# A change to a kernel

A Trainium2 kernel in raw Bass. Each change is traced through the code before it is run; then its result is given, and at the end why.

## The inputs

From the reference program:

~~~python
D_MODEL = 2048
BATCH = 1
SEQ = 512
DEPTH = 1
DEC_BATCH = 8
DEC_SEQ = 1
PAST_LEN = 2048
PAGE_SIZE = 128
D_ATT = D_MODEL // 2
D_LRU = D_MODEL - D_ATT
HEAD_DIM = 128
N_ATT_HEADS = D_ATT // HEAD_DIM
N_LRU_BLOCKS = 8
LRU_BLOCK = D_LRU // N_LRU_BLOCKS
CONV_W = 4
LRU_C = 8.0
D_FF = 4 * D_MODEL
Q_BLOCK = 128
D_IN_COLS = 3 * D_ATT + N_ATT_HEADS + 2 * D_LRU
EPS = 1e-6
NEG_INF = -1e30
kernel_name = 'hymba_rglru_fox_decode_step'
~~~

The reference program's inputs, by name, type and shape:

~~~text
x_prompt: float32 [1, 512, 2048]
x_sample: float32 [8, 1, 2048]
cache_k: float32 [1, 160, 128, 8, 128]
cache_v: float32 [1, 160, 128, 8, 128]
cache_logf: float32 [1, 160, 128, 8]
state_conv: float32 [1, 8, 3, 1024]
state_h: float32 [1, 8, 1024]
page_table: int32 [8, 16]
g_mix: float32 [1, 2048]
w_in: float32 [1, 2048, 5128]
b_f: float32 [1, 8]
w_conv: float32 [1, 4, 1024]
b_conv: float32 [1, 1024]
w_gate_a: float32 [1, 8, 128, 128]
b_gate_a: float32 [1, 1024]
w_gate_x: float32 [1, 8, 128, 128]
b_gate_x: float32 [1, 1024]
lru_lambda: float32 [1, 1024]
g_att_out: float32 [1, 1024]
g_lru_out: float32 [1, 1024]
w_out: float32 [1, 2048, 2048]
g_ffn: float32 [1, 2048]
w_up: float32 [1, 2048, 8192]
w_down: float32 [1, 8192, 2048]
g_final: float32 [2048]
~~~

## The kernel

This version passes the check below. Parts that the changes do not touch are left out, as marked.

~~~python
from contextlib import ExitStack
import concourse.bass as bass
from concourse import mybir
F32 = mybir.dt.float32
F32R = mybir.dt.float32r
I32 = mybir.dt.int32
U32 = mybir.dt.uint32
ALU = mybir.AluOpType
ACT = mybir.ActivationFunctionType
AX = mybir.AxisListType
RED = bass.bass_isa.ReduceOp
P = 128
# ... lines 13 to 15 left out
def hymba_step(nc, x_prompt, x_sample, cache_k, cache_v, cache_logf, state_conv, state_h, page_table,
# ... lines 17 to 20 left out
    SEQ, D = x_prompt.shape[1], x_prompt.shape[2]
    NB = x_sample.shape[0]
    T = SEQ + NB
    HT = T // 2
    HB = SEQ - HT
    KD = D // P
    NH, HD = cache_k.shape[3], cache_k.shape[4]
    DA = NH * HD
    NL = (D - DA) // P
    NPG = page_table.shape[1]
    FF = w_up.shape[2]
    CW = w_conv.shape[1]
    TT = SEQ // P
# ... lines 34 to 38 left out
    NHH = NH // 2
    VQ = P // NHH
# ... lines 41 to 48 left out
    U_Q, U_L = 1, 1 + NH
# ... lines 50 to 56 left out
    OPS = UPS + DOWNS
    SLOT = tuple(i % 3 for i in range(UPS)) + (2, 0, 1, 2, 1, 0, 1, 2)
# ... lines 59 to 69 left out
    xT_spill = nc.dram_tensor("xT_spill", [P, KD, T], F32, kind="Internal").ap()
    with ExitStack() as ctx:
        def sb(name, shape, dt=F32, scope=ctx):
            return scope.enter_context(nc.sbuf_tensor(name, shape, dt))
# ... lines 74 to 79 stand in the diff
        sb("WH0_ring", [P, 1024], scope=tmp_scope)
        TMP0 = sb("TMP0", [P, 1024], scope=tmp_scope)
        sb("W_ring", [P, 3 * 1024], scope=tmp_scope)
        TMP1 = sb("TMP1", [P, 1024], scope=tmp_scope)
        TMP = [TMP0, TMP1]
# ... lines 85 to 91 stand in the diff
        XH = sb("XH", [P, KD, T], F32R, x_scope)
        XLF = sb("XLF", [P, KD, T], scope=tmp_scope)
        tmp_scope.close()
        XL = sb("XL", [P, KD, T], F32R, x_scope)
# ... lines 96 to 102 stand in the diff
        CNEG = sb("CNEG", [P, NL], scope=loop_scope)
        H0 = sb("H0", [P, NL, NB], scope=loop_scope)
        CST = sb("CST", [P, NL, NB * (CW - 1)], scope=loop_scope)
        XT = sb("XT", [P, TT, D], scope=first_scope)
# ... lines 107 to 129 left out
        first_scope.close()
        KR = sb("KR", [P, NKS, NH * HD], scope=mix_scope)
        VR = sb("VR", [P, NVS, NH * HD], scope=mix_scope)
        PP = sb("PP", [P, NH, NPG], scope=mix_scope)
        VOS = sb("VOS", [P, 2, HD], scope=mix_scope)
# ... lines 135 to 141 stand in the diff
        ktok = qcur[:, :].rearrange("p (j d) -> p j d", j=TT)
# ... lines 143 to 148 stand in the diff
        SC = sb("SC", [P, NH, NPG], scope=mix_scope)
        SHF = sb("SHF", [P, NH, NPG], scope=mix_scope)
        KS = sb("KS", [P, NH, NB], scope=mix_scope)
        VS = sb("VS", [P, NH, NB], scope=mix_scope)
        MX = sb("MX", [P, NH, NB], scope=mix_scope)
        M8 = sb("M8", [P, NH], scope=mix_scope)
        MALL = sb("MALL", [P, NH], scope=mix_scope)
        MR = sb("MR", [NH, 1], scope=mix_scope)
        MD = sb("MD", [NH, NH], scope=mix_scope)
# ... lines 158 to 166 left out
        SSL, SSA, RSL, RSA, NMEAN, TA, TB = (kr[:, n * T:(n + 1) * T] for n in range(7))
# ... lines 168 to 199 left out
        tile_out = [sem(f"tile_out{s}") for s in range(2)]
        consts_ready, table_in, xs_in = sem("consts_ready"), sem("table_in"), sem("xs_in")
# ... lines 202 to 207 left out
        spilled = sem("spilled")
# ... lines 209 to 218 left out
        cum_ps, suf_ps, cum_ready = sem("cum_ps"), sem("suf_ps"), sem("cum_ready")
        logf_out, pgt_in = sem("logf_out"), sem("pgt_in")
        qcol_ready, qb_ps, qb_ready = sem("qcol_ready"), sem("qb_ps"), sem("qb_ready")
        k_full = [sem(f"k_full{s}") for s in range(NKS)]
        v_full = [sem(f"v_full{s}") for s in range(NVS)]
        vo_clear, vo_saved, vo_cols = sem("vo_clear"), sem("vo_saved"), sem("vo_cols")
        k_scored, v_used = sem("k_scored"), sem("v_used")
        dve_prod = sem("dve_prod")
        qdf_ready, s_done, nm_ready, exp_done = sem("qdf_ready"), sem("s_done"), sem("nm_ready"), sem("exp_done")
# ... lines 228 to 253 left out
        def at(n, half):
            return n % 2, n // 2 + half
        def out_of_banks(t):
            return [(tile_out[0], (t + 1) // 2), (tile_out[1], t // 2)]
# ... lines 258 to 260 left out
        def one(i):
            return bass.ds(i, 1)
# ... lines 263 to 285 left out
        def slot_free(c, i):
            if isinstance(c, int) and c == 0 and i < UPS + 3:
                return tile_done, T_F + (3, 3, 4)[i - UPS]
            prev = max(n for n in range(i - OPS, i) if SLOT[n % OPS] == SLOT[i])
# ... lines 290 to 317 left out
        def _(sp):
# ... lines 319 to 347 left out
            sp.dma_start(xT_spill, A[:, :, :]).then_inc(spilled, 16)
# ... lines 349 to 361 left out
            sp.wait_ge(cum_ready, 3)
# ... lines 363 to 368 left out
            def step(i, head, prev, nxt, older=True):
# ... lines 370 to 372 left out
                for q in range(4):
# ... lines 374 to 380 left out
                    if head and q == 1:
                        if prev:
                            sp.wait_ge(gates_ps, i)
                        sp.dma_start(GW[:, 0, :], w_gate_a[0, one(i), :, :].rearrange("a p c -> p (a c)")).then_inc(gw_full, 16)
                        sp.dma_start(GW[:, 1, :], w_gate_x[0, one(i), :, :].rearrange("a p c -> p (a c)")).then_inc(gw_full, 16)
# ... lines 386 to 475 left out
            sp.wait_ge(k_out, NH * 16)
            sp.wait_ge(v_out, NH * 16)
        @block.gpsimd
# ... lines 479 to 487 stand in the diff
            pool.wait_ge(x_t, KD)
            pool.wait_ge(xs_t, 1)
            pool.wait_ge(ss0_ready, 1)
            pool.affine_select(out=low[:, :], in_=ones[:, :], compare_op=ALU.is_gt, fill=0.0, base=0,
                               pattern=[[-1, P]], channel_multiplier=1).then_inc(masks_ready, 1)
            pool.affine_select(out=tri[:, :], in_=ones[:, :], compare_op=ALU.is_ge, fill=0.0, base=0,
# ... lines 494 to 496 left out
            pool.affine_select(out=later_v, in_=low[:, :].rearrange("p (b n) -> p b n", b=NB), compare_op=ALU.is_gt,
                               fill=0.0, base=NPG, pattern=[[NPG, NB], [0, NPG]], channel_multiplier=-1)\
# ... lines 499 to 504 left out
            def load_keys(i, b):
                g = pool.value_load(PGT[0:1, one(i * NPG + b)], min_val=0, max_val=cache_k.shape[1] - 1)
                pool.dma_start(KR[:, b % NKS, :], k_pages[one(g), :, :].rearrange("a p f -> p (a f)")).then_inc(k_full[b % NKS], 16)
            def square_sum(n):
# ... lines 509 to 511 left out
                dst, w = (SSL, T) if n < NH else (SSA, SEQ)
                pool.tensor_tensor(dst[:, 0:w], dst[:, 0:w], NSQ[n % 2][:, 0:w], ALU.add).then_inc(nsq_used, 1)
# ... lines 514 to 532 left out
            pool.wait_ge(cum_ready, 3)
# ... lines 534 to 543 left out
            def accumulate(n, j0=0):
                with pool.Fori(j0, KD // 2 if n or j0 else KD // 2 - 2) as j:
                    for s in range(2):
# ... lines 547 to 549 left out
                        pool.tensor_tensor(ACC[:, :], ACC[:, :], SQ[:, s, :], ALU.add).then_inc(acc_used, 1)
# ... lines 551 to 565 left out
        def _(act):
            def split_hi(n, half, tiles=None, peeled=False):
# ... lines 568 to 571 left out
                nc.scalar.activation(WH[slot][:, :], RAW[:, slot, :], ACT.Copy).then_inc(hi_done, 1)
# ... lines 573 to 583 left out
            def head_square(n):
# ... lines 585 to 588 left out
                nc.scalar.activation(NSQ[n % 2][:, 0:w], A[:, k, 0:w], ACT.Square).then_inc(nsq_ready, 1)
            def lru_out(u):
                for m in range(2):
# ... lines 592 to 597 left out
                    nc.scalar.activation(A[:, k, :].rearrange("p (c t) -> p c t", c=2), pair_view(slot), ACT.Copy)\
                        .then_inc(tile_out[slot], 1)
# ... lines 600 to 616 left out
            nc.scalar.activation(PRM[:, :], PS[:, 7, 0:P], ACT.Copy).then_inc(table_ready, 1)
# ... lines 618 to 626 left out
            nc.scalar.activation(RS0[:, SEQ:T], PS[:, 6, KD * NB:(KD + 1) * NB], ACT.Copy).then_inc(rs0_ready, 1)
            split_hi(1, 0, peeled=True)
            for k in range(KD):
                act.wait_ge(xn_ready, k + 1)
                nc.scalar.activation(XH[:, k, :], XN0[:, k % 2, :], ACT.Copy).then_inc(xh_ready, 1)
            def query_out(n, half, k):
                slot = tile_wait(n, half)
                nc.scalar.activation(A[:, one(k), :].rearrange("p a (c t) -> p (a c) t", c=2),
                                     pair_view(slot), ACT.Copy).then_inc(tile_out[slot], 1)
            split_hi(U_Q + 1, 0)
            act.wait_ge(spilled, 16)
# ... lines 638 to 646 left out
            for g in range(2):
                act.wait_ge(past_t, g + 1)
                nc.scalar.activation(LT[:, 4 * g:4 * g + 4, :], PS[:, 4 + g, :], ACT.Copy).then_inc(past_ready, 1)
            split_hi(U_L - 1, 0)
            query_out(U_L - 2, 0, NH - 2)
            for g in range(2):
                act.wait_ge(suf_ps, g + 1)
                nc.scalar.activation(SUF[:, 4 * g:4 * g + 4, :, :], PS[:, 4 + g, :].rearrange("p (h b n) -> p h b n", h=4, b=NB),
                                     ACT.Copy).then_inc(cum_ready, 1)
            act.wait_ge(cum_ps, 1)
            nc.scalar.activation(FT[:, :, :], PS[:, 6, 0:TT * NH].rearrange("p (j h) -> p j h", j=TT), ACT.Copy,
# ... lines 658 to 663 stand in the diff
                ba, bx = PRM[:, one(R_BA + h)], PRM[:, one(R_BX + h)]
                nc.scalar.activation(PR[:, 0:SEQ], PS[:, 4, :], ACT.Sigmoid, bias=ba)
                nc.scalar.activation(PR[:, SEQ:T], PS[:, 6, 0:NB], ACT.Sigmoid, bias=ba)
                nc.scalar.activation(PR[:, T:T + SEQ], PS[:, 5, :], ACT.Sigmoid, bias=bx)
# ... lines 668 to 670 left out
                nc.scalar.activation(PT[:, 0:T], PR[:, 0:T], ACT.Tanh, scale=CPOS[:, one(h)])
                nc.scalar.activation(PR[:, 0:T], PR[:, 0:T], ACT.Exp, scale=CNEG[:, one(h)]).then_inc(decay_done, 1)
                between()
                act.wait_ge(ratio_ready, h + 1)
                nc.scalar.activation(PT[:, 0:T], PT[:, 0:T], ACT.Sqrt).then_inc(root_done, 1)
# ... lines 676 to 686 left out
            def transposed(h):
                for n, (c0, c1, bank) in enumerate(((0, 512, 4), (512, 896, 5), (896, 1280, 6))):
                    act.wait_ge(pt_ps, 3 * h + n + 1)
                    nc.scalar.activation(PT[:, c0:c1], PS[:, bank, 0:c1 - c0], ACT.Copy).then_inc(pt_ready, 1)
# ... lines 691 to 694 left out
            def values_out(h):
                act.wait_ge(v_used, NPG * (h + 1))
                nc.scalar.activation(VOS[:, :, :], VO.rearrange("p (a d) -> p a d", a=2), ACT.Copy).then_inc(vo_saved, 1)
            def values_in_place(h):
                act.wait_ge(vo_cols, h + 1)
                nc.scalar.activation(PVS[:, :, h] if isinstance(h, int) else PVS[:, :, one(h)].rearrange("p h a -> p (h a)"),
                                     VO_COLS, ACT.Copy).then_inc(pvs_ready, 1)
            def rows_out(full, dst, samples, i):
                nc.scalar.activation(dst[:, 0:HT], PS[:, 2 * full, 0:HT], ACT.Copy)
                nc.scalar.activation(dst[:, HT:SEQ], PS[:, 2 * full + 1, 0:HB], ACT.Copy)
                nc.scalar.activation(samples[:, one(i), :].rearrange("p a b -> p (a b)"), PS[:, 2 * full + 1, HB:HT], ACT.Copy)\
                    .then_inc(tile_out[full], 1)
            def step(i, head, prev, older=True, final=False):
                def broadcast_query():
                    if head:
                        act.wait_ge(qb_ps, i + 1)
# ... lines 711 to 722 left out
                if head:
                    slot = tile_wait(U_L, 2 * i)
# ... lines 725 to 729 left out
                if head:
                    if prev:
                        act.wait_ge(s_done, i)
# ... lines 733 to 739 left out
                if head:
                    rows_out(tile_wait(U_L + 1, 2 * i), vT, VS, i)
# ... lines 742 to 744 left out
                if head:
                    slot = tile_wait(U_L + 2, 2 * i)
# ... lines 747 to 751 left out
                    nc.scalar.activation(XW[:, W3 + SEQ:].rearrange("p (b j) -> p b j", j=CW)[:, :, W3],
                                         PS[:, 2 * slot + 1, HB:HT], ACT.Copy).then_inc(tile_out[slot], 1)
# ... lines 754 to 769 left out
                    slot = tile_wait(U_L + 3, 2 * i)
                    nc.scalar.activation(PT[:, T:2 * T].rearrange("p (a t) -> p a t", a=2), pair_view(slot),
                                         ACT.Gelu_apprx_tanh).then_inc(tile_out[slot], 1)
# ... lines 773 to 821 left out
            nc.scalar.activation(XH[:, 0:NH, SEQ:T], MG, ACT.Copy).then_inc(sample_hi, 1)
# ... lines 823 to 827 left out
            nc.scalar.activation(VROW.rearrange("p (a n) -> p a n", a=2), PS[0:NB, 6:8, :], ACT.Copy).then_inc(tail_ready, 1)
            lru_out(7)
            out_hi(9)
            def square_out(k):
                act.wait_ge(a_final, k + 1)
                act.wait_ge(acc_used, KD + k + 1)
                nc.scalar.activation(SQ[:, k % 2, :], A[:, k, :], ACT.Square).then_inc(acc_sq, 1)
# ... lines 835 to 837 left out
            for u in range(CH):
                if u < CH - 1:
                    out_hi(CH + u + 2)
                for a in (2 * u, 2 * u + 1):
                    act.wait_ge(x_final, a + 1)
                    act.wait_ge(acc_used, a + 1)
                    nc.scalar.activation(SQ[:, a % 2, :], A[:, OUT_ORDER[a], :], ACT.Square).then_inc(acc_sq, 1)
# ... lines 845 to 849 left out
            def ring_hi(c, i):
# ... lines 851 to 856 left out
                nc.scalar.activation(RING_H[SLOT[i]], RB[b], ACT.Copy).then_inc(f_hi, 1)
            def squares(n, sl):
# ... lines 859 to 861 left out
                nc.scalar.activation(HH[:, n, sl], hf[:, n, sl], ACT.Copy).then_inc(h_ready, 1)
# ... lines 863 to 879 left out
            def up_pair(c, j):
# ... lines 881 to 886 left out
                nc.scalar.activation(hf[:, 2 * j + 1, half[0]], PS[:, 0, 0:HT], ACT.Copy).then_inc(c_first, 1)
# ... lines 888 to 896 left out
            def down(c, first=False):
                if not first:
                    hidden_21(c, 1)
                for d in range(DOWNS - 1):
# ... lines 901 to 903 left out
                    if first and d == 4:
                        act.wait_ge(t_raw, 3)
                        nc.scalar.activation(XH[:, 0:KB, HT:T], XLF[:, 0:KB, HT:T], ACT.Copy).then_inc(t_hi, 1)
                ring_hi(c + 1, 1)
            def combined_hi(g):
                act.wait_ge(t_raw, g + 1)
                ks = slice(4 * g, 4 * g + 4)
                for n, s in enumerate((1.0, -1.0, -1.0)):
                    nc.scalar.activation(TH[n][:, ks, :], TF[n][:, ks, :], ACT.Copy, scale=s).then_inc(t_hi, 1)
            for n in range(CF):
# ... lines 914 to 918 left out
                nc.scalar.activation(hf[:, n, :].rearrange("p (a t) -> p a t", a=2), pair_view(slot), ACT.Relu).then_inc(tile_out[slot], 1)
# ... lines 920 to 934 left out
            def ys_rows(k):
                bank = 6 + k % 4 // 2
                act.wait_ge(y_t, k + 4)
                nc.scalar.activation(YS[:, k * P:(k + 2) * P], PS[0:NB, bank, 0:2 * P], ACT.Copy).then_inc(ys_ready[bank - 6], 1)
# ... lines 939 to 959 left out
            for j in range(2):
                nc.scalar.activation(YT[:, j, :], YT[:, j, :], ACT.Copy, scale=RK[:, j:j + 1]).then_inc(y_scaled[0], 1)
            nc.scalar.activation(YS[:, :], YS[:, :], ACT.Copy, scale=RK[0:NB, TT:TT + 1]).then_inc(y_scaled[0], 1)
        @block.vector
        def _(dve):
# ... lines 965 to 982 left out
            def inverse_root(g, y, m, banks, tiles):
                dve.wait_ge(root_ready, g)
                V.tensor_scalar(m.rearrange("p (a t) -> p a t", a=2), PS[:, banks:banks + 2, 0:HT], 1.0 / (P * tiles), EPS,
                                ALU.mult, ALU.add).then_inc(ms_read, 1)
                return inverse(y, m)
            def head_lo(k):
                dve.wait_ge(xh_ready, KD + (k + NH) % KD + 1)
                w = T if k >= NH else SEQ
                V.scalar_tensor_tensor(XL[:, k, 0:w], A[:, k, 0:w], PRM[:, R_GATT + k:R_GATT + k + 1],
                                       XH[:, k, 0:w].bitcast(F32), ALU.mult, ALU.subtract).then_inc(xl_ready, 1)
# ... lines 993 to 1002 left out
            V.tensor_scalar(MS0[:, :], MS0[:, :], 1.0 / D, EPS, ALU.mult, ALU.add).then_inc(ms0_ready, 1)
# ... lines 1004 to 1008 left out
            V.tensor_scalar(DGS[:, :], ident[0:NB, 0:NB], RK0[0:NB, TT:TT + 1], None, ALU.mult).then_inc(dg_ready, 1)
# ... lines 1010 to 1014 left out
            for k in range(0, KD, 2):
# ... lines 1016 to 1022 left out
                for n in (k, k + 1):
                    dve.wait_ge(xh_ready, n + 1)
                    V.tensor_tensor(XL[:, n, :], XN0[:, n % 2, :], XH[:, n, :].bitcast(F32), ALU.subtract).then_inc(xl_ready, 1)
# ... lines 1026 to 1029 left out
            V.tensor_scalar(YH[:, :].rearrange("p (a t) -> p a t", a=2), pair_view(slot)[0:NH], BF[:, 0:1], None, ALU.add)\
                .then_inc(tile_out[slot], 1)
# ... lines 1032 to 1055 left out
            V.scalar_tensor_tensor(LS[:, :, :], YF[:, :, :], 0.0, Z2[:, :, :], ALU.min, ALU.subtract).then_inc(logf_ready, 1)
# ... lines 1057 to 1062 left out
                .then_inc(state_ready, 1)
            dve.wait_ge(gather_in, 32)
            V.tensor_reduce(TOT[:, :], LG[:, :, :].rearrange("p k h -> p h k"), AX.X, ALU.add)
            dve.drain()
# ... lines 1067 to 1072 stand in the diff
                    split_lo(U_Q + 3 + s, j)
            dve.wait_ge(cum_ready, 3)
            V.memset(XW[:, 0:CW - 1], 0.0)
            def score(i, pages):
                for b in pages:
                    dve.wait_ge(k_full[b % NKS], 16 * (NPG // NKS * i + b // NKS + 1))
                    V.tensor_tensor(KR[:, b % NKS, :], KR[:, b % NKS, :], QB[:, :], ALU.mult).then_inc(dve_prod, 1)
                    dve.wait_ge(dve_prod, NPG * i + b + 1)
                    V.tensor_reduce(SC[:, :, b], KR[:, b % NKS, :].rearrange("p (h d) -> p h d", h=NH), AX.X, ALU.add)\
                        .then_inc(k_scored, 1)
            def denominators(h):
# ... lines 1084 to 1090 stand in the diff
                dve.wait_ge(decay_done, h + 1)
                V.tensor_tensor(U, R, R, ALU.mult)
                dve.drain()
                V.scalar_tensor_tensor(TH, U, 1.0, TH, ALU.add, ALU.mult).then_inc(ratio_ready, 1)
                meanwhile()
# ... lines 1096 to 1107 stand in the diff
            def conv(i):
                V.tensor_copy(XW[:, CW - 1 + SEQ:].rearrange("p (b j) -> p b j", j=CW)[:, :, 0:CW - 1],
                              CST[:, one(i), :].rearrange("p a (b j) -> p (a b) j", b=NB))
                dve.drain()
                dve.wait_ge(tile_out[1], at(U_L + 2, 2 * i)[1] + 1)
                tails = XW[:, CW - 1 + SEQ:].rearrange("p (b j) -> p b j", j=CW)
                for j in range(CW):
                    w = PRM[:, one(R_CONV + j * NL + i)]
                    for dst, src in ((XC[:, 0:SEQ], XW[:, j:j + SEQ]), (XC[:, SEQ:T], tails[:, :, j])):
# ... lines 1117 to 1124 left out
            def maximum(h):
# ... lines 1126 to 1128 left out
                V.tensor_scalar(MD[:, :], ident[0:NH, 0:NH], MR[:, 0:1], None, ALU.mult).then_inc(md_ready, 1)
            def shift(h, top, first=False):
                if not first:
                    dve.wait_ge(pp_ready, h)
                V.tensor_copy(MX[:, :, h] if isinstance(h, int) else MX[:, :, one(h)].rearrange("p h a -> p (h a)"), top)
                V.tensor_tensor(SHF[:, :, :], SC[:, :, :], top.unsqueeze(2).to_broadcast([P, NH, NPG]), ALU.subtract)\
                    .then_inc(shifted, 1)
            def step(i, head, prev, first=False, final=False):
# ... lines 1137 to 1155 stand in the diff
                if head:
                    score(i, range(2, 4))
                    split_lo(U_L + 2, 2 * i)
                if prev:
# ... lines 1160 to 1162 left out
                if prev:
# ... lines 1164 to 1176 left out
                if head:
# ... lines 1178 to 1183 left out
                    split_lo(U_L + 4, 2 * i)
                    if not prev:
                        score(i, range(12, 14))
                if head and not final:
                    last_scores(i)
            def last_scores(i):
                score(i, range(14, NPG))
                dve.drain()
# ... lines 1192 to 1200 stand in the diff
                dve.wait_ge(s_done, h + 1)
                for t in range(TT):
                    bank, c = S_AT[t]
                    V.tensor_reduce(NM[:, t:t + 1], PS[:, bank, c:c + (t + 1) * P], AX.X, ALU.max, negate=True)
# ... lines 1205 to 1218 left out
            step(NH - 1, True, True, final=True)
            prod, lfd, SN, DR, MM = mrg[0:5]
            E1, E2 = mrg[5:7]
            tmp = mrg[7]
            def heads_between():
                for k in range(NH + 4, KD - 1):
                    head_lo(k)
# ... lines 1226 to 1234 stand in the diff
            dve.wait_ge(mall_ready, 1)
            shift(NB - 1, MALL[:, :])
            denominators(NB - 1)
            normalized(NH - 1)
            split_lo(U_O + 3, 0)
            V.tensor_copy(QS, A[:, 0:NH, SEQ:T]).then_inc(queries_saved, 1)
# ... lines 1241 to 1264 left out
            V.tensor_tensor(E2, SN, MM, ALU.subtract).then_inc(merge_sub, 1)
# ... lines 1266 to 1279 left out
            V.tensor_tensor(MG, prod, PRM[:, R_GATT:R_GATT + NH].unsqueeze(2).to_broadcast([P, NH, NB]), ALU.mult).then_inc(merged, 1)
            V.tensor_tensor(MQ, prod, prod, ALU.mult)
            dve.drain()
            V.tensor_reduce(SSA[:, SEQ:T], MQ.rearrange("p h b -> p b h"), AX.X, ALU.add).then_inc(sample_ss, 1)
# ... lines 1284 to 1286 left out
            V.tensor_tensor(XL[:, 0:NH, SEQ:T], MG, XH[:, 0:NH, SEQ:T].bitcast(F32), ALU.subtract).then_inc(sample_lo, 1)
            def scaled(*tiles):
                for a in tiles:
                    k = OUT_ORDER[a]
                    slot, w = at(U_O + a, 0)
                    dve.wait_ge(tile_out[slot], w + 1)
                    V.tensor_tensor(A[:, k, :], A[:, k, :], RSL, ALU.mult)
                dve.drain()
                for a in tiles:
                    k = OUT_ORDER[a]
                    dve.wait_ge(xr_full[a % NXR], 16 * (a // NXR + 1))
                    V.tensor_tensor(A[:, k, :], A[:, k, :], XR[a % NXR], ALU.add).then_inc(xr_used, 1)
            def add_heads(u):
                for m, tmp_t in enumerate((TA, TB)):
                    slot = tile_wait(U_O + KD + 2 * u + m, 0)
                    V.tensor_tensor(tmp_t.rearrange("p (c t) -> p c t", c=2), pair_view(slot), RSA.rearrange("p (c t) -> p c t", c=2),
                                    ALU.mult).then_inc(tile_out[slot], 1)
                    dve.drain()
                    k = out_tile(u, m)
                    V.tensor_tensor(A[:, k, :], A[:, k, :], tmp_t, ALU.add).then_inc(x_final, 1)
            def ffn_lo(a):
                k = OUT_ORDER[a]
                dve.wait_ge(xh_ready, 2 * KD + a + 1)
                V.scalar_tensor_tensor(XL[:, k, :], A[:, k, :], PRM[:, R_GFFN + k:R_GFFN + k + 1], XH[:, k, :].bitcast(F32),
                                       ALU.mult, ALU.subtract).then_inc(xl_ready, 1)
# ... lines 1312 to 1325 left out
            def ring_lo(c, i):
                dve.wait_ge(f_hi, op_count(c, i) + 1)
                V.tensor_tensor(RING_L[SLOT[i]], RB[op_block(i)], RING_H[SLOT[i]].bitcast(F32), ALU.subtract).then_inc(f_lo, 1)
            def hidden_lo(c, n, sl, count):
                dve.wait_ge(h_ready, count)
                V.tensor_tensor(HL[:, n, sl], hf[:, n, sl], HH[:, n, sl].bitcast(F32), ALU.subtract).then_inc(hl_ready, 1)
# ... lines 1332 to 1336 left out
            def sum_1(c, j):
# ... lines 1338 to 1340 left out
                V.tensor_tensor(RB[b[1]], RB[b[1]], RB[b[2]], ALU.add).then_inc(f_sum, 1)
            def sum_2(c, j):
# ... lines 1343 to 1345 left out
                V.tensor_tensor(RB[b[1]], RB[b[1]], RB[b[0]], ALU.add).then_inc(f_sum, 1)
            def sum_3(c, j):
                b = BLOCKS[j]
                V.tensor_tensor(RB[b[2]], RB[b[2]], RB[b[0]], ALU.add).then_inc(f_sum, 1)
            def sum_4(c, j):
                b = BLOCKS[j]
                dve.wait_ge(f_lo, op_count(c, PROD * j + 3) + 1)
                V.tensor_tensor(RB[b[3]], RB[b[3]], RB[b[1]], ALU.add).then_inc(f_sum, 1)
            def combine(c, j, dst, src, bank, products_done):
                dve.wait_ge(up_done, up_count(c, PROD * j + products_done))
                V.tensor_tensor(dst, src, PS[:, bank, 0:HT], ALU.add).then_inc(combined_done, 1)
# ... lines 1357 to 1404 left out
            def down(c, first=False):
# ... lines 1406 to 1409 left out
                for d in range(DOWNS):
# ... lines 1411 to 1420 left out
                    if first and d == 5:
                        dve.wait_ge(t_hi, 7)
                        V.tensor_tensor(XL[:, 0:KB, HT:T], XLF[:, 0:KB, HT:T], XH[:, 0:KB, HT:T].bitcast(F32),
                                        ALU.subtract).then_inc(t_lo, 1)
# ... lines 1425 to 1452 left out
            def combined_lo(g):
                ks = slice(4 * g, 4 * g + 4)
                for n, s in enumerate((1.0, -1.0, -1.0)):
                    dve.wait_ge(t_hi, 3 * g + n + 1)
                    V.scalar_tensor_tensor(TL[n][:, ks, :], TF[n][:, ks, :], s, TH[n][:, ks, :].bitcast(F32),
                                           ALU.mult, ALU.subtract).then_inc(t_lo, 1)
# ... lines 1459 to 1469 left out
            for n in range(CF):
# ... lines 1471 to 1474 left out
                if n == 0:
                    dve.wait_ge(ss_done, 3)
                    V.tensor_scalar(RS[:, :].rearrange("p (a t) -> p a t", a=2), PS[:, 4:6, 0:HT], 1.0 / D, EPS,
                                    ALU.mult, ALU.add).then_inc(ms_read, 1)
# ... lines 1479 to 1522 left out
        def _(pe):
            mm = nc.tensor.matmul
# ... lines 1525 to 1539 left out
            def unit(n, half, tile, tile_half, insert={}, kts=range(KD), first=True, last=True, ready=None):
                slot, w = at(n, half)
                pair, tw = at(tile, tile_half)
                if first:
                    pe.wait_ge(lo_done, 2 * w + slot + 1)
                    if not (isinstance(tw, int) and tw == 0):
                        pe.wait_ge(tile_out[pair], tw)
# ... lines 1547 to 1553 left out
            def out_products(u, m, kts, insert={}, ready=None):
# ... lines 1555 to 1557 left out
                if kts[0] == k0:
                    pe.wait_ge(tile_out[pair], tw)
                last = kts[-1] == k0 + NH - 1
# ... lines 1561 to 1582 left out
            pe.wait_ge(consts_ready, 5)
# ... lines 1584 to 1587 left out
            for j in range(TT):
# ... lines 1589 to 1596 left out
                if j == 2:
                    pe.wait_ge(table_in, 16 * 10)
                    tr(PS[:, 7, 0:P], PRW[:, :], ident[:, :]).then_inc(table_t, 1)
# ... lines 1600 to 1603 left out
            mm(PS[:, 6, KD * NB:(KD + 1) * NB], ones[0:NB, :], DGS[:, :], start=True, stop=True).then_inc(rs0_ps, 1)
# ... lines 1605 to 1619 left out
            tr(PS[0:NB, 4, TT * NH:(TT + 1) * NH], YH[:, SEQ:T], ident[0:NH, 0:NH]).then_inc(logit_t, 1)
# ... lines 1621 to 1645 left out
            def values(h, b0):
                if b0 == 0:
                    pe.wait_ge(pp_ready, h + 1)
                    if isinstance(h, int) and h == 0:
                        pe.wait_ge(vo_clear, 1)
                    else:
                        pe.wait_ge(pvs_ready, h)
                for b in (b0, b0 + 1):
                    pe.wait_ge(v_full[b % NVS], 16 * (NPG // NVS * h + b // NVS + 1))
                    for n in range(NH):
                        half, m = n // NHH, n % NHH
                        ins = mm(PS[VQ * m:VQ * m + 1, 7, half * HD:(half + 1) * HD], PP[:, n, b:b + 1],
                                 VR[:, b % NVS, n * HD:(n + 1) * HD], start=b == 0 and half == 0, stop=b == NPG - 1,
                                 skip_group_check=True)
                    ins.then_inc(v_used, 1)
            def value_cols(h):
                pe.wait_ge(vo_saved, h + 1)
                for half in range(2):
# ... lines 1664 to 1678 stand in the diff
                for j in range(TT):
                    bank, c = PT_BANK[j]
                    for t in range(j, TT):
                        ins = tr(PS[:, bank, c + (t - j) * P:c + (t - j + 1) * P],
                                 PR[:, P_AT[t] + j * P:P_AT[t] + (j + 1) * P], ident[:, :])
# ... lines 1684 to 1719 left out
            def sample_rows():
                pe.wait_ge(ms_read, 2)
                for src, b0 in ((KS, 4), (VS, 6)):
                    for h in range(NH):
                        ins = tr(PS[0:NB, b0 + h // 4, (h % 4) * P:(h % 4 + 1) * P], src[:, h, :], ident[:, :])
                ins.then_inc(tail_t, 1)
            def step(i, head, prev, older=True, final=False):
                def queries():
# ... lines 1728 to 1736 stand in the diff
                    tr(MT_PS, M8[:, :], ident[:, :]).then_inc(mt_ps, 1)
                def max_all():
                    pe.wait_ge(md_ready, i)
                    mm(MAX_PS, ones[0:NH, :], MD[:, :], start=True, stop=True).then_inc(max_ps, 1)
# ... lines 1741 to 1747 left out
                def rows():
                    pe.wait_ge(tile_out[1], at(U_L, 2 * i)[1] + 1)
                    if prev:
                        pe.wait_ge(pt_ready, 3 * i)
                    for j in range(TT):
                        ins = tr(PS[:, 5, j * P:(j + 1) * P], kT[:, j * P:(j + 1) * P], ident[:, :])
                    ins.then_inc(ktr_ps, 1)
                    pe.wait_ge(tile_out[0], at(U_L + 1, 2 * i)[1] + 1)
                    for j in range(TT):
                        ins = tr(PS[:, 6, j * P:(j + 1) * P], vT[:, j * P:(j + 1) * P], ident[:, :])
# ... lines 1758 to 1764 stand in the diff
                    extra[0, 25] = max_all
                    extra[1, 5] = head_scores
                    extra[2, 7] = lambda: transpose_probs(i - 1)
                    extra[2, 19] = lambda: attend(i - 1)
                def places(q, n):
                    f = []
                    if prev and (q, n) in VALUES_AT:
# ... lines 1772 to 1777 left out
                for q in range(4):
                    insert = {n: places(q, n) for n in range(2 * KD)}
                    if final and q == 3:
                        unit(U_L + q, 2 * i, U_L + q, 2 * i, insert, kts=range(NH, KD), last=False).then_inc(xn_freed, 1)
# ... lines 1782 to 1799 left out
            pe.wait_ge(cum_ready, 3)
# ... lines 1801 to 1806 left out
            slot, w = at(U_O, 0)
            pe.wait_ge(lo_done, 2 * w + slot + 1)
            for k in range(NH, KD):
                for m in range(2):
                    out_products(0, m, [k], ready={0: (xl_ready, KD + k - NH + 1)})
                if k == NH + 1:
                    values(last_b - 1, 10)
# ... lines 1814 to 1820 stand in the diff
                         27: [lambda: values(last_b, 2)]})
            out_unit(3, {3: [lambda: values(last_b, 4)], 11: [lambda: values(last_b, 6)], 19: [lambda: values(last_b, 8)],
                         27: [lambda: values(last_b, 10)]})
# ... lines 1824 to 1846 left out
            BANK = (0, 1, 2, 0, 2, 1, 2)
            def up_pair(c, j):
                n = pair_count(c, j)
                for q in range(PROD):
# ... lines 1851 to 1875 left out
                    dst = PS[:, BANK[q], 0:HT]
# ... lines 1877 to 1892 left out
            def down(c):
                for d in range(DOWNS):
# ... lines 1895 to 1898 left out
                    if isinstance(c, int) and c == 0 and d == 1:
                        for p in range(2):
                            pe.wait_ge(tile_out[p], (T_F + CF - p + 1) // 2)
# ... lines 1902 to 1962 left out
            mm(PS[0:NB, 6, 2 * P + TT:2 * P + TT + 1], ACC[:, SEQ:T], ones[:, 0:1], start=True, stop=True).then_inc(ss_done, 1)
# ... lines 1964 to 1972 left out
    NB, S1 = a['x_sample'].shape[:2]
# ... lines 1974 to 1984 left out
~~~

## The check

Each version is built for the chip and then run in the instruction-level simulator with its race detector on. The run must end, and the outputs must be finite and agree with the reference within bounds. A version can fail by a data race, a semaphore race, a deadlock, NaN or inf, wrong values, a read of memory that it has not written, or a refusal by the build. The simulator fills memory that was never written with NaN and refuses most reads of bytes that still belong to an earlier tile. The race detector takes semaphore waits and drains, with what follows from them, as order. Queue order serves between TensorE's matmuls and transposes, except in the row-tile case below; on another engine it does not order a compute instruction's write after an earlier compute instruction's read, whatever the distance. It also counts as data races, when nothing orders them, two engines on one PSUM bank and 32-partition quadrant, reads included; two matmuls from different row tiles of one tiling mode into one bank and quadrant; and two Pool instructions in which different Q7 cores both read or both write the same 16 partitions, the cores being counted from each operand's start partition. A wait on an engine's compute instruction covers its earlier compute instructions. Most reads of SBUF or PSUM bytes last written under another tensor's name are refused, padding included.

## Change 1, to the kernel above

~~~diff
--- before.py
+++ after.py
@@ -74,6 +74,11 @@
         def sem(name):
             return ctx.enter_context(nc.semaphore(name))
         PS = ctx.enter_context(nc.psum_tensor("PS", [P, 8, 512], F32))
+        row_scope = ExitStack()
+        sb("A_heads", [P, KD - 2, T], scope=row_scope)
+        QROW = sb("QROW", [P, T], F32R, row_scope)
+        FROW = sb("FROW", [P, T], F32R, row_scope)
+        row_scope.close()
         A = sb("A", [P, KD, T])
         RAW = sb("RAW", [P, 2, 2048])
         tmp_scope = ExitStack()
@@ -85,7 +90,8 @@
         tmp_scope.close()
         WH = [sb(f"WH{s}", [P, 2048], F32R) for s in range(2)]
         WL = [sb(f"WL{s}", [P, 2048], F32R) for s in range(2)]
-        ident = sb("ident", [P, P])
+        ident_r = sb("ident_r", [P, P], F32R)
+        ident = ident_r[:, :].bitcast(F32)
         ones = sb("ones", [P, P])
         PRM = sb("PRM", [P, P])
         first_scope, mix_scope, ffn_scope, x_scope = ExitStack(), ExitStack(), ExitStack(), ExitStack()
@@ -96,7 +102,10 @@
         loop_scope = ExitStack()
         PGT = sb("PGT", [1, NB * NPG], I32, loop_scope)
         SUF = sb("SUF", [P, NH, NB, NPG], scope=loop_scope)
-        maskneg = sb("maskneg", [P, P], scope=loop_scope)
+        maskneg = sb("maskneg", [P, P], F32R, loop_scope)
+        SEL = sb("SEL", [P, 2, NH], scope=loop_scope)
+        SELQ = sb("SELQ", [P, 2], F32R, loop_scope)
+        SELF = sb("SELF", [P, 1], F32R, loop_scope)
         FT = sb("FT", [P, TT, NH], scope=loop_scope)
         LS = sb("LS", [P, TT + 2, NH], scope=loop_scope)
         CPOS = sb("CPOS", [P, NL], scope=loop_scope)
@@ -135,7 +144,6 @@
         DEN = sb("DEN", [P, NH, NB], scope=mix_scope)
         PVS = sb("PVS", [P, NH, NB], scope=mix_scope)
         QB = sb("QB", [P, NH * HD], scope=mix_scope)
-        QCOL = sb("QCOL", [P, NH], scope=mix_scope)
         GW = sb("GW", [P, 2, P], scope=mix_scope)
         qcur = sb("qcur", [P, SEQ], scope=mix_scope)
         kT = sb("kT", [P, SEQ], scope=mix_scope)
@@ -143,6 +151,8 @@
         vtok = sb("vtok", [P, TT, HD], scope=mix_scope)
         PR = sb("PR", [P, 1280], scope=mix_scope)
         vT = PR[:, 0:SEQ]
+        FLAST = sb("FLAST", [P, SEQ], F32R, tmp_scope)
+        tmp_scope.close()
         PT = sb("PT", [P, 1280], scope=mix_scope)
         XC = sb("XC", [P, T], scope=mix_scope)
         XW = sb("XW", [P, CW - 1 + SEQ + NB * CW], scope=mix_scope)
@@ -479,9 +489,9 @@
         def _(pool):
             pool.memset(ident[:, :], 0.0).then_inc(consts_ready, 1)
             pool.memset(ones[:, :], 1.0).then_inc(consts_ready, 1)
-            pool.memset(maskneg[:, :], 0.0).then_inc(consts_ready, 1)
+            pool.memset(maskneg[:, :].bitcast(F32), 0.0).then_inc(consts_ready, 1)
             pool.wait_ge(consts_ready, 3)
-            pool.affine_select(out=ident[:, :], in_=ident[:, :], compare_op=ALU.not_equal, fill=1.0, base=0,
+            pool.affine_select(out=ident_r[:, :], in_=ident_r[:, :], compare_op=ALU.not_equal, fill=1.0, base=0,
                                pattern=[[-1, P]], channel_multiplier=1).then_inc(consts_ready, 1)
             pool.affine_select(out=maskneg[:, :], in_=maskneg[:, :], compare_op=ALU.is_ge, fill=NEG, base=0,
                                pattern=[[-1, P]], channel_multiplier=1).then_inc(consts_ready, 1)
@@ -658,6 +668,13 @@
                                  scale=-1.0 / SCALE).then_inc(cum_ready, 1)
             split_hi(U_L, 0)
             query_out(U_L - 1, 0, NH - 1)
+            act.wait_ge(vo_clear, 1)
+            act.wait_ge(cum_ready, 4)
+            for r in range(0, P, VQ):
+                nc.scalar.activation(QROW[r:r + NH, 0:SEQ], PS[r:r + NH, 4, :], ACT.Copy)
+            for r in (0, VQ):
+                ins = nc.scalar.activation(FROW[r:r + NH, 0:SEQ], PS[r:r + NH, 6, :], ACT.Copy)
+            ins.then_inc(cum_ready, 1)
             act.wait_ge(state_ready, 2)
             def gates(h, after_sigmoids, between):
                 act.wait_ge(gates_ps, h + 1)
@@ -1067,6 +1084,11 @@
             dve.wait_ge(masks_ready, 3)
             V.tensor_tensor(MT[:, :, :], later[:, :].unsqueeze(1).to_broadcast([P, NH, P]),
                             TOT[:, :].unsqueeze(2).to_broadcast([P, NH, P]), ALU.mult).then_inc(tot_ready, 1)
+            dve.wait_ge(spilled, 16)
+            V.memset(QROW[:, :].bitcast(F32), 0.0)
+            V.memset(FROW[:, :].bitcast(F32), 0.0)
+            for n in range(2):
+                V.tensor_tensor(SEL[:, n, :], ident[:, 2 * VQ * n:2 * VQ * n + NH], ident[:, 2 * VQ * n + VQ:2 * VQ * n + VQ + NH], ALU.add)
             V.memset(VO, 0.0).then_inc(vo_clear, 1)
             with dve.Fori(0, NH // 2 - 1) as j:
                 for s in range(2):
@@ -1084,7 +1106,7 @@
                 dve.wait_ge(pp_ready, h + 1)
                 V.tensor_reduce(DEN[:, :, h] if isinstance(h, int) else DEN[:, :, one(h)].rearrange("p h a -> p (h a)"),
                                 PP[:, :, :], AX.X, ALU.add)
-            def recurrence(h, meanwhile):
+            def recurrence(h, meanwhile, final=False, last=False):
                 R, I, TH, U = PR[:, 0:T], PR[:, T:2 * T], PT[:, 0:T], XW[:, CW - 1:CW - 1 + T]
                 dve.wait_ge(sig_done, h + 1)
                 V.tensor_tensor(I, I, XC[:, :], ALU.mult)
@@ -1096,12 +1118,18 @@
                 dve.wait_ge(root_done, h + 1)
                 V.tensor_tensor(I, I, TH, ALU.mult)
                 dve.drain()
+                if last:
+                    V.tensor_copy(FLAST[:, :], FROW[:, 0:SEQ].bitcast(F32))
                 V.tensor_tensor_scan(XC[:, 0:SEQ], PR[:, 0:SEQ], PR[:, T:T + SEQ], 0.0, ALU.mult, ALU.add)
                 V.tensor_tensor(XC[:, SEQ:T], PR[:, SEQ:T], H0[:, one(h), :].rearrange("p a b -> p (a b)"), ALU.mult)
                 dve.drain()
                 V.tensor_tensor(XC[:, SEQ:T], XC[:, SEQ:T], PR[:, T + SEQ:2 * T], ALU.add)
                 dve.drain()
                 dve.wait_ge(tile_out[0], at(U_L + 3, 2 * h)[1] + 1)
+                if final:
+                    dve.wait_ge(qb_ps, NB)
+                if last:
+                    dve.wait_ge(s_done, NH - 1)
                 V.tensor_copy(HALL[:, :, one(h)].rearrange("p r a -> p (r a)"), XC[:, SEQ - 1:T])
                 V.tensor_tensor(A[:, one(NH + h), :].rearrange("p a t -> p (a t)"), XC[:, :], PT[:, T:2 * T], ALU.mult)\
                     .then_inc(lru_done, 1)
@@ -1137,19 +1165,22 @@
                 h = i - 1
                 if head:
                     if not prev:
+                        dve.wait_ge(cum_ready, 5)
+                        for r in (VQ, 3 * VQ):
+                            V.tensor_tensor(QROW[r:r + NH, 0:SEQ], PS[r:r + NH, 4, :], QROW[r:r + NH, 0:SEQ].bitcast(F32), ALU.subtract)
+                        V.tensor_tensor(FROW[VQ:VQ + NH, 0:SEQ], PS[VQ:VQ + NH, 6, :], FROW[VQ:VQ + NH, 0:SEQ].bitcast(F32),
+                                        ALU.subtract).then_inc(cum_ready, 1)
                         split_lo(U_L + 1, 0)
-                        for s, v in out_of_banks(U_L):
-                            dve.wait_ge(s, v)
-                    V.tensor_copy(QCOL[:, :], A[:, 0:NH, SEQ + i] if isinstance(i, int) else
-                                  A[:, 0:NH, one(SEQ + i)].rearrange("p h a -> p (h a)")).then_inc(qcol_ready, 1)
+                    V.tensor_copy(SELQ[:, :], SEL[:, :, i] if isinstance(i, int) else
+                                  SEL[:, :, one(i)].rearrange("p n a -> p (n a)")).then_inc(qcol_ready, 1)
                 if prev:
                     def meanwhile():
                         maximum(h)
                         split_lo(U_L + 1, 2 * i)
                         dve.wait_ge(max_ps, h + 1)
                         shift(h, MAX_PS, first)
-                    recurrence(h, meanwhile)
-                    diagonal(h)
+                    recurrence(h, meanwhile, final=final)
+                    next_query(h)
                 if head:
                     dve.wait_ge(qb_ready, i + 1)
                     score(i, range(0, 2))
@@ -1192,9 +1223,8 @@
                 V.tensor_tensor(SC[:, :, :], SC[:, :, :], SUF[:, :, one(i), :].rearrange("p h a n -> p h (a n)"), ALU.add)
                 dve.drain()
                 V.tensor_reduce(M8[:, :], SC[:, :, :], AX.X, ALU.max).then_inc(m8_ready, 1)
-            def diagonal(h):
-                V.tensor_tensor(PT[:, 0:SEQ].rearrange("p (j k) -> p j k", j=TT), ident[:, :].unsqueeze(1).to_broadcast([P, TT, P]),
-                                FT[:, :, one(h)].to_broadcast([P, TT, P]), ALU.mult)
+            def next_query(h):
+                V.tensor_copy(SELF[:, :], SEL[:, 0, one(h)])
                 dve.wait_ge(k_out, 16 * (h + 1))
                 V.tensor_copy(qcur[:, :], A[:, one(h), 0:SEQ].rearrange("p a t -> p (a t)")).then_inc(qdf_ready, 1)
             def row_maxima(h):
@@ -1226,9 +1256,9 @@
                 split_lo(U_O + 1, 0)
             for k in range(NH + 2, NH + 4):
                 head_lo(k)
-            recurrence(NH - 1, heads_between)
+            recurrence(NH - 1, heads_between, last=True)
             head_lo(KD - 1)
-            diagonal(NH - 1)
+            next_query(NH - 1)
             last_scores(NB - 1)
             split_lo(U_O + 2, 0)
             row_maxima(NH - 1)
@@ -1664,15 +1694,28 @@
                     ins = mm(VO_COLS[:, half * NHH:(half + 1) * NHH], VOS[:, half, :], ident[:, 0:P:VQ], start=half == 0, stop=True,
                              skip_group_check=True)
                 ins.then_inc(vo_cols, 1)
-            def scores(h):
+            def rows_of_all():
+                slot, w = at(U_L - 1, 0)
+                pe.wait_ge(tile_out[slot], w + 1)
+                for n in range(NH):
+                    for r in range(2):
+                        p = 2 * VQ * (n // 4) + VQ * r
+                        mm(PS[p:p + NH, 4, n % 4 * P:(n % 4 + 1) * P], A[:, n, SEQ:T], ident[:, :], start=True, stop=True,
+                           skip_group_check=True)
+                for j in range(TT):
+                    for r in range(2):
+                        ins = mm(PS[VQ * r:VQ * r + NH, 6, j * P:(j + 1) * P], FT[:, j, :], ident[:, :], start=True, stop=True,
+                                 skip_group_check=True)
+                ins.then_inc(cum_ready, 1)
+            def scores(h, last=False):
                 pe.wait_ge(qdf_ready, h + 1)
                 for t in range(TT):
                     bank, c = S_AT[t]
                     n = (t + 1) * P
                     dst = PS[:, bank, c:c + n]
                     mm(dst, qcur[:, t * P:(t + 1) * P], kT[:, 0:n], start=True, stop=False)
-                    mm(dst, ones[:, :], PT[:, 0:n], start=False, stop=False)
-                    ins = mm(dst[:, n - P:n], ident[:, :], maskneg[:, :], start=False, stop=True)
+                    mm(dst, SELF[:, 0:1].to_broadcast([P, P]), (FLAST if last else FROW)[:, 0:n], start=False, stop=False)
+                    ins = mm(dst[:, n - P:n], ident_r[:, :], maskneg[:, :], start=False, stop=True)
                 ins.then_inc(s_done, 1)
             def transpose_probs(h):
                 pe.wait_ge(p_norm, h + 1)
@@ -1728,9 +1771,10 @@
                     pe.wait_ge(qcol_ready, i + 1)
                     if prev:
                         pe.wait_ge(sig_done, i)
-                    for n in range(NH):
-                        ins = mm(PS[:, 4 + n // 4, n % 4 * P:(n % 4 + 1) * P], QCOL[:, n:n + 1].to_broadcast([P, P]), ident[:, :],
-                                 start=True, stop=True)
+                    else:
+                        pe.wait_ge(cum_ready, 6)
+                    for n in range(2):
+                        ins = mm(PS[:, 4 + n, :], SELQ[:, n:n + 1].to_broadcast([P, P]), QROW[:, 0:SEQ], start=True, stop=True)
                     ins.then_inc(qb_ps, 1)
                 def max_rows():
                     pe.wait_ge(m8_ready, i)
@@ -1758,7 +1802,9 @@
                     ins.then_inc(vtr_ps, 1)
                 extra = {}
                 if head:
-                    extra[0, 13] = queries
+                    if not prev:
+                        extra[0, 5] = rows_of_all
+                    extra[0, 13 if prev else 23] = queries
                     extra[3, 7] = rows
                 if prev:
                     extra[0, 15] = max_rows
@@ -1814,7 +1860,7 @@
                 if k == NH + 4:
                     values(last_b - 1, 12)
             def head_scores():
-                scores(h)
+                scores(h, last=True)
                 value_cols(last_b - 1)
             out_unit(1, {3: [lambda: values(last_b - 1, 14)], 13: [head_scores]})
             out_unit(2, {7: [lambda: transpose_probs(h)], 13: [lambda: values(last_b, 0)], 19: [lambda: attend(h)],
~~~

### Trace

**Step 1, the hunks in order.** Constants: KD=16, NH=8, NB=8, T=520, TT=4, VQ=32, U_L=9.
- `row_scope`: `A_heads` (14 tiles), `QROW`, `FROW`, closed before `A`, so they lie over A.
- `ident_r` is F32R, `ident` its F32 view.
- `maskneg` becomes F32R; `SEL`, `SELQ`, `SELF` are new.
- `QCOL` goes; `FLAST` is opened and closed just before `PT`.
- Pool: memset through a bitcast, `affine_select` into `ident_r`.
- ACT: waits vo_clear 1 and cum_ready 4, fills QROW and FROW from banks 4 and 6, increments cum_ready.
- DVE: waits spilled, memsets QROW and FROW, builds SEL.
- `recurrence`: FLAST copy, waits on qb_ps 8 and s_done 7.
- `step`: low parts, `SELQ`; the `out_of_banks` waits go.
- `diagonal` becomes `next_query`; the last call of `recurrence` takes `last=True`.
- PE: `rows_of_all`, new `scores`, new `queries` at (0,13) or (0,23).

**Step 2, aliasing.** `A_heads` takes 14·2080 = 29120 bytes, a multiple of 32, and each of QROW and FROW 2080 = 65·32. At a 32-byte granule QROW is A tile 14, FROW is tile 15, and the end meets A's end at 33280. The allocator's granule is not printed; 2080-byte A-shaped widths fit one of 32.

Who next touches these bytes as A? `recurrence` writes `A[:, one(NH + h), :]`, so tile 14 at h=6 and tile 15 at h=7, all 520 columns, which replaces every byte written under the other names. Earlier trips, h=0..5, write tiles 8..13. `head_lo(14)` in `heads_between` and `head_lo(KD - 1)` both follow the corresponding writes.

**Step 3, before the memsets.** Old contents of tiles 14 and 15 are x, read by the spill. `dve.wait_ge(spilled, 16)` covers that read. DVE's own earlier reads of A need more than queue order; `dve.drain()` after the TOT reduction stands between. Could the wait deadlock? SP's spill stands before its own `sp.wait_ge(cum_ready, 3)`, and ACT already stops on spilled before its later query work. The waits between SP's start and the spill are left out, so only this much is shown.

**Step 4, cum_ready.** Two SUF copies and FT give 3. PE passes `pe.wait_ge(cum_ready, 3)` before the steps, then `rows_of_all` gives 4. ACT waits 4 and gives 5; DVE waits 5 and gives 6; `queries` of step 0 waits 6. Each increment is made after the previous value was reached, so no wait can be met by a different increment.

Is there a cycle? ACT's `split_hi(U_L, 0)` and `query_out(U_L - 1...)` precede its new waits, so PE can start unit 9 and reach place 5. `rows_of_all` waits tile_out[0] ≥ 5: units 0, 2, 4, 6, 8 give exactly five. vo_clear comes before DVE's split loop. DVE does `split_lo(U_L + 1, 0)` before SELQ, the old order, and PE's place 23 is still inside unit 9. No printed line makes a loop.

**Step 5, values in QROW.** For n=0, p is 0 and 32, columns 0:128; n=5 gives p=64 and 96, columns 128:256. The output is `A[:, n, SEQ:T]` transposed, row b being sample b. ACT rounds all four groups; DVE replaces rows 32 and 96 by PSUM minus rounded. SEL[:, n, i] has ones at 64n+i and 64n+32+i. Thus bank 4+n receives high plus low of query i for heads 4n..4n+3, the former layout. Rows outside the groups are zero from the memset, so no NaN meets the selector's zeros.

Order: SEL and the memsets precede `V.memset(VO, 0.0).then_inc(vo_clear, 1)`; ACT waits on it, and DVE's wait on 5 follows it, covering DVE's own read of SEL.

**Step 6, PSUM.** Banks 4 and 5 were last read by the SUF copies and bank 6 by the FT copy; cum_ready 3 covers all. Writers are PE only, then ACT after 4, then DVE after 5, then PE after 6: no two engines overlap. All the `rows_of_all` products have K=128, starting at row 0, so no differing row tiles. The Trainium skill (PSUM) says `first_mm` clears bits over bank × quadrant and not data; no group here is left open across products, and columns written earlier keep their values. Bank 6's next printed PE use, the vT transposes, comes behind `queries`. Output starts 0, 32, 64, 96 are column-tile starts.

**Step 7, later trips of SELQ.** At i=3 DVE rewrites SELQ; it had waited qb_ready 3 in the step before, which ACT gives after qb_ps. The removed `out_of_banks` waits ordered reads of A's queries by DVE. The qcur copy still reads them, but cum_ready 5 comes from ACT after its last `query_out`, which closes it. At i=7 the wait qb_ps 8 in `recurrence(6)` protects QROW: queries 7 needs qcol_ready 8, already issued by DVE, and sig_done 7, which `recurrence(6)` itself waited on. It is met.

**Step 8, the row term in scores.** FROW rows h and 32+h are high and low of FT for head h; `SELF` selects both, and the result is added to every output row as ones times the diagonal was. SELF is rewritten before the k_out wait, so is PE finished with it? `row_maxima` waits s_done for the previous head, and the passing order places it before the next step's query copy as far as printed. RAW: qdf_ready is on the later qcur copy and covers it.

**Step 9, last head.** FLAST covers PT columns 0:512. It is written after root_done, the product with TH and a drain, so TH is no longer needed. The Gelu part at 520:1040 is untouched. `scores(h, last=True)` reads FLAST; `transposed` then rewrites PT 0:512 in full, after pt_ps, hence after the scores. FROW's reader in `scores(6)` is closed by `dve.wait_ge(s_done, NH - 1)`, value 7, and DVE's own FROW read by the drains before tile 15 is written. `scores(6)` sits in step 7 and needs nothing of recurrence 7.

**Step 10, operand legality.** In each new F32R product both sides are F32R: SELQ/QROW, SELF/FROW or FLAST, ident_r/maskneg. Their data writers output F32R, except the memset zeros in QROW, FROW, ident_r and maskneg, written as F32; zero needs no rounding, and whether the builder objects is not printed. Mask and ones stay usable after rounding; high plus low keeps the precision. DVE's new instructions take one PSUM input and one SBUF input at the same start partition. Pool touches only SBUF. Space grows by about a hundred bytes; the total cannot be formed.

**Step 11, weighing.** No fault was followed to its end. The riskiest new access is the memset and later reuse of A's tiles 14 and 15; `dve.wait_ge(spilled, 16)`, `dve.wait_ge(qb_ps, NB)` and `dve.wait_ge(s_done, NH - 1)` close it. The remaining doubt is a builder rule for zeros under F32R, or an unseen user of those tiles. The forecast is a pass.

Verdict before the run: it passes the check (chance of passing: 77 in 100).

### Result

The version passed the check. It also gave the right result on a Trainium2 chip.

## Why change 1 passed

A near version read memory that it had not written, or went out of bounds:

~~~text
RuntimeError: Attempt to read data for sbuf tensor SELF (id: 30) accessed memory that's uninitialized
~~~

From that version to this one:

~~~diff
--- before.py
+++ after.py
@@ -1225,4 +1225,5 @@
                 V.tensor_reduce(M8[:, :], SC[:, :, :], AX.X, ALU.max).then_inc(m8_ready, 1)
             def next_query(h):
+                V.tensor_copy(SELF[:, :], SEL[:, 0, one(h)])
                 dve.wait_ge(k_out, 16 * (h + 1))
                 V.tensor_copy(qcur[:, :], A[:, one(h), 0:SEQ].rearrange("p a t -> p (a t)")).then_inc(qdf_ready, 1)
~~~

The change replaces the old diagonal operand `PT[:, 0:n]` by a rank-one product. `scores` now reads `SELF[:, 0:1].to_broadcast([P, P])` against `FROW` (or `FLAST`). `SELF` is a new tensor, so every head's product depends on someone filling it first.

The only printed writer is `V.tensor_copy(SELF[:, :], SEL[:, 0, one(h)])` in `next_query`. It stands before the `qcur` copy, which carries `.then_inc(qdf_ready, 1)`. PE begins `scores` with `pe.wait_ge(qdf_ready, h + 1)`. By the check's statement, a wait on an engine's compute instruction covers its earlier compute instructions, so the `SELF` copy is ordered as well as the `qcur` copy. The source is also filled early: the loop over `SEL[:, n, :]` sets column h of `SEL[:, 0, :]` to ones at rows h and 32+h, and these pick the rounded part and the remainder of `FROW`.

The near version differs by that one copy. Its semaphores still count correctly, because `qdf_ready` hangs on the `qcur` copy, so PE goes ahead and reads `SELF` with no writer. The message names `SELF` and says uninitialized, which fits exactly. The rule, that memory must be written before it is read, comes from the check and the message. The passing version also gave the right result on a chip.

The trace in hindsight. Step 8 decided it: it named the `SELF` write and the `FROW` rows h and 32+h that `SELF` selects, and closed the read with `qdf_ready`, which is the place the near version broke.

Step 10 is false in "DVE's new instructions take one PSUM input and one SBUF input": that holds for the three subtractions into `QROW` and `FROW`, while the `SEL` add takes two SBUF views of `ident`, and the memsets and copies take no such pair.

Step 8's claim that `row_maxima` precedes the next query copy inside the steps rested on left-out lines. Step 2 assumed the 32-byte granule. The pass settles step 10's doubt about F32 zeros under F32R operands, and the doubt about other users of tiles 14 and 15, as far as the check shows.

To carry over. When a matmul operand is replaced by a selector held in a new tensor, find the instruction that fills that tensor for each head, and check that it stands before the increment the matmul waits on; a correct semaphore count alone does not show the write exists.
